# A change to a kernel

A Trainium2 kernel in raw Bass. Each change is traced through the code before it is run; then its result is given, and at the end why.

## The inputs

From the reference program:

~~~python
D_MODEL = 2048
BATCH = 1
SEQ = 256
DEPTH = 2
CHUNK = 64
EPS = 1e-6
D_MIX = D_MODEL
D_LRU = D_MIX // 2
LRU_BLOCKS = 16
LRU_BLOCK = D_LRU // LRU_BLOCKS
CONV_WIDTH = 4
LRU_C = 8.0
HEAD_DIM = 64
N_Q_HEADS = (D_MIX - D_LRU) // HEAD_DIM
N_KV_HEADS = 2
Q_PER_KV = N_Q_HEADS // N_KV_HEADS
Q_DIM = N_Q_HEADS * HEAD_DIM
KV_DIM = N_KV_HEADS * HEAD_DIM
IN_COLS = 2 * D_LRU + Q_DIM + 2 * KV_DIM
WINDOW = 128
WINDOW_CHUNKS = WINDOW // CHUNK
S5_GROUP = 16
S5_GROUPS = D_MODEL // S5_GROUP
S5_STATE = 64
D_FF = 4 * D_MODEL
N_EVEN = (DEPTH + 1) // 2
N_ODD = DEPTH // 2
NEG_INF = -1e30
kernel_name = "hybrid_rglru_swa_sink_s5_trunk"
~~~

The reference program's inputs, by name, type and shape:

~~~text
x: float32 [1, 256, 2048]
mix_norm_e: float32 [1, 2048]
w_in_e: float32 [1, 2048, 3328]
conv_w: float32 [1, 4, 1024]
conv_b: float32 [1, 1024]
lru_wa: float32 [1, 16, 64, 64]
lru_ba: float32 [1, 1024]
lru_wx: float32 [1, 16, 64, 64]
lru_bx: float32 [1, 1024]
lru_lambda: float32 [1, 1024]
q_gain: float32 [1, 64]
k_gain: float32 [1, 64]
sinks: float32 [1, 16]
w_out_e: float32 [1, 2048, 2048]
mix_norm_o: float32 [1, 2048]
s5_lam_re: float32 [1, 128, 64]
s5_lam_im: float32 [1, 128, 64]
s5_log_step: float32 [1, 128]
s5_b_re: float32 [1, 128, 64, 16]
s5_b_im: float32 [1, 128, 64, 16]
s5_c_re: float32 [1, 128, 16, 64]
s5_c_im: float32 [1, 128, 16, 64]
s5_d: float32 [1, 2048]
w_glu: float32 [1, 2048, 4096]
ffn_norm: float32 [2, 2048]
w_up: float32 [2, 2048, 8192]
w_down: float32 [2, 8192, 2048]
~~~

## The kernel

This version passes the check below. Parts that the changes do not touch are left out, as marked.

~~~python
from contextlib import ExitStack, contextmanager
import math
import concourse.bass as bass
from concourse import mybir
F32 = mybir.dt.float32
F32R = mybir.dt.float32r
ACT = mybir.ActivationFunctionType
ALU = mybir.AluOpType
AX = mybir.AxisListType
P = 128
D = 2048
L = 256
KC = D // P
EPS = 1e-6
DL = D // 2
LC = DL // P
# ... lines 17 to 26 left out
NU = KC // UK
# ... lines 28 to 44 left out
P_GT = P_XB + 4
P_OUT = P_GT + 4
P_MLP0 = P_OUT + 8
# ... lines 48 to 51 left out
GATE0 = ATT0 + 2 * LC
G_MIX0, G_MIX1, G_FF0, G_FF1, C_D, C_CW, C_CB = 0, 16, 32, 48, 64, 80, 112
# ... lines 54 to 58 left out
    def __init__(self, sem, value=0):
        self.sem, self.start, self.count, self.seen = sem, value, 0, 0
# ... lines 61 to 86 left out
def trunk_kernel(nc, x, mix_norm_e, w_in_e, conv_w, conv_b, lru_wa, lru_ba, lru_wx, lru_bx, lru_lambda,
# ... lines 88 to 91 left out
    with ctx:
        def sb(name, shape, dt=F32, on=ctx):
            return on.enter_context(nc.sbuf_tensor(name, shape, dt))
        def sem(name):
            return ctx.enter_context(nc.semaphore(name))
# ... lines 97 to 103 left out
        with ExitStack() as o:
            xc = sb("xc", [P, LC, L], on=o)
            lr = sb("lr", [P, LC, L], on=o)
# ... lines 107 to 111 left out
        A2 = sb("A2", [P, KC, 2 * L], F32R)
# ... lines 113 to 137 left out
        with ExitStack() as o:
            lt = sb("lt", [P, LC, L], on=o)
# ... lines 140 to 144 left out
        gT = sb("gT", [P, LC, L])
        wax = sb("wax", [P, 2, LC, P])
        with ExitStack() as o:
            la = sb("la", [P, LC, L], on=o)
# ... lines 149 to 153 left out
        cross = sb("cross", [P, 2, 2, L])
# ... lines 155 to 205 left out
        pair_read = sem("pair_read")
# ... lines 207 to 214 left out
        rms_var = sem("rms_var")
        rms_root = sem("rms_root")
        par_t = sem("par_t")
        par_ready = sem("par_ready")
        xt_done = sem("xt_done")
        dve_seq = sem("dve_seq")
        pool_seq = sem("pool_seq")
        s5_exp = sem("s5_exp")
        s5_arg = sem("s5_arg")
        s5_small = sem("s5_small")
        lru_sp = sem("lru_sp")
        xb_ready = sem("xb_ready")
        g_ready = sem("g_ready")
        conv_done = sem("conv_done")
# ... lines 229 to 234 stand in the diff
        lru_h = sem("lru_h")
        lru_y = sem("lru_y")
        qk_sq = sem("qk_sq")
        qk_sum = sem("qk_sum")
        qk_var = sem("qk_var")
        qk_root = sem("qk_root")
        qk_norm = sem("qk_norm")
        qk_wide = sem("qk_wide")
        q_normed = sem("q_normed")
        kd_ready = sem("kd_ready")
        v_t = sem("v_t")
        v_ready = sem("v_ready")
        scored = sem("scored")
        maxed = sem("maxed")
# ... lines 249 to 286 left out
        def steps_of(c):
            return slice(TPC * c, TPC * c + TPC)
# ... lines 289 to 307 left out
                .to_broadcast([P, TPC, 2, NC4])
        def sin_of(c):
            return slot[:, c % NSLOT, S_SIN:S_ALL].rearrange("p (t k n) -> p t k n", t=TPC, k=2)
        root18 = pb[0:NH, 0].rearrange("p n q -> p (n q)")[:, 0:L]
        def out_unit(u):
            return (u // 2, 2 + u % 2) if u < 8 else (u % 4, (u - 8) // 4)
        def out_banks(p):
            b = 2 * ((P_OUT + p) % 2)
            return ps[:, b:b + 2, :] if p < 2 else px[:, 2 * (p - 2):2 * (p - 2) + 2, :]
        def squares_of(j, c):
            return pt[:, j % 2].rearrange("p n q -> p (n q)")[:, c * L:c * L + L]
        def wide_root(half):
            return px[:, half // 2, (half % 2) * L:(half % 2) * L + L]
        def out_before(j):
            return {6: range(5), 7: range(5, 6), 8: range(6, 8)}[j]
# ... lines 323 to 329 stand in the diff
            for j in range(first):
                body(j, j % 2)
            mid = (n_pairs - first - last) // 2
            if mid:
                with trips(eng, mid, *per_pair) as i:
                    body(i * 2 + first, 0)
                    body(i * 2 + (first + 1), 1)
            for j in range(n_pairs - last, n_pairs):
                body(j, j % 2)
        @block.sync
        def _(sp):
            def load_pair(g, wide, row0, col0, turn=0):
                for s in range(NU):
                    if not (isinstance(g, int) and g == 0):
                        sp.wait_ge(lo_split, (g - 1) * NU + (s + 1))
                    src = wide[bass.ds(row0 + (s + turn) % NU * UK * P, UK * P), bass.ds(col0, TW)]
# ... lines 346 to 373 left out
            for k, w in enumerate((lru_wa, lru_wx)):
                for h in range(2):
                    half = slice(64 * h, 64 * h + 64)
# ... lines 377 to 381 left out
            for u in range(4 * NU):
                p, s = out_unit(u)
                sp.wait_ge(lo_split, P_OUT * NU + u - NU + 1)
                src = w_out[s * UK * P:(s + 1) * UK * P, p * TW:(p + 1) * TW]
                sp.dma_start(raw[:, u % NU], src.rearrange("(c p) n -> p c n", p=P)).then_inc(landed[u % NU], 16)
            for j in range(4, 8):
                load_pair(P_OUT + j, w_out, 0, j * TW)
# ... lines 389 to 441 left out
        def _(pe):
# ... lines 443 to 456 left out
            def first_unit(u):
                s, h = divmod(u, 2)
                pe.wait_ge(lo_split, u + 1)
                pe.wait_ge(a1_ready, 2 * (s + 1))
                for t in range(2):
                    for c in range(UK):
                        k = s * UK + c
                        cols = slice(t * P, t * P + P)
                        wide = lambda: mm(ps[:, 2 * h + t, :], Wh[:, u % NU, c, cols], A1[:, k, :],
                                          start=(k == 0), stop=(k == KC - 1))
                        half = lambda: mm(ps[:, 2 * h + t, 0:L], Wl[:, u % NU, c, cols], A1[:, k, 0:L],
                                          start=False, stop=False)
                        if k == KC - 1:
                            half()
                            last = wide()
                        else:
# ... lines 473 to 481 stand in the diff
                    if ready is not None:
                        pe.wait_ge(ready, base + per_unit * (s + 1))
                    for t in range(2):
                        for c in range(UK):
                            n = s * UK + c
                            k = (n + turn * UK) % KC
                            cols = slice(t * P, t * P + P)
                            wide = lambda: mm(ps[:, b + t, :], Wh[:, s, c, cols], A[:, k, :],
                                              start=(n == 0), stop=(n == KC - 1))
                            half = lambda: mm(ps[:, b + t, 0:L], Wl[:, s, c, cols], A[:, k, 0:L],
                                              start=False, stop=False)
                            if n == KC - 1:
                                half()
                                last = wide()
                            else:
                                wide()
                                last = half()
                    last.then_inc(unit_done, 1)
                    if beside:
                        beside(s)
# ... lines 502 to 505 left out
            def phase(g0, n, A, **ready):
                def body(j, d):
                    pair(j + g0, (g0 + d) % 2, A, **ready)
                double_pairs(pe, n, body)
# ... lines 510 to 549 left out
            pair(2, 0, A1)
            head_sums(0)
            head_sums(1)
            for g in range(3, P_XB):
                pair(g, g % 2, A1)
# ... lines 555 to 563 left out
            def scores(i):
# ... lines 565 to 569 left out
                for n in range(NCH):
                    for h in range(2):
                        half = slice(64 * h, 64 * h + 64)
# ... lines 573 to 606 left out
            def beside(n):
                if n == SLOT_SUM:
                    head_sums(4)
                    values()
                if n == SLOT_WIDE:
                    pe.wait_ge(qk_norm, 1)
                    pe.wait_ge(zeroed, 2)
                    pe.wait_ge(v_ready, 1)
                    widen(LC, 7)
                    for i in range(LC - 1):
                        last = widen(i, i)
                    last.then_inc(qk_wide, 1)
                if n == SLOT_Q:
                    pe.wait_ge(kd_ready, 1)
                    widen(LC - 1, 7).then_inc(qk_wide, 1)
                i, odd = divmod(n - ATT0, 2)
                if not odd and 0 <= i < LC:
                    scores(i)
                if not odd and 0 <= i - 2 < LC:
                    transpose_probs(i - 2)
                if odd and 0 <= i - 2 < LC:
                    weigh_values(i - 2)
                if 0 <= n - GATE0 < LC:
                    gates(n - GATE0)
            for g in range(P_XB, P_OUT):
                pair(g, g % 2, A1, beside=lambda s: beside((g - P_XB) * NU + s))
            for u in range(4 * NU):
                p, s = out_unit(u)
                if u == 0:
                    pe.wait_ge(pair_read, P_OUT - 1)
                if u == 2:
                    pe.wait_ge(pair_read, P_OUT)
# ... lines 639 to 641 left out
                    pe.wait_ge(p_copied, LC)
                pe.wait_ge(lo_split, P_OUT * NU + u + 1)
                pe.wait_ge(a2_ready, {2: 4, 3: 8, 0: 12, 1: 16}[s])
                for t in range(2):
                    for c in range(UK):
                        k = s * UK + c
                        cols = slice(t * P, t * P + P)
                        start, stop = (s, c) == (2, 0), (s, c) == (1, UK - 1)
                        wide = lambda: mm(out_banks(p)[:, t, :], Wh[:, u % NU, c, cols], A2[:, k, :], start=start, stop=stop)
                        half = lambda: mm(out_banks(p)[:, t, 0:L], Wl[:, u % NU, c, cols], A2[:, k, 0:L],
                                          start=False, stop=False)
                        if stop:
                            half()
                            last = wide()
                        else:
# ... lines 657 to 663 stand in the diff
                if c >= 1:
                    pe.wait_ge(ct_ready, c)
                for k in range(2):
                    for g in range(2):
                        last = mm(ct_bank()[64 * g:64 * g + 64, k, :], craw[:, k, c, :], identg[:, g], start=True, stop=True)
                last.then_inc(ct_mm, 1)
            def s5_b_rows(c):
                pe.wait_ge(bp_ready, c + 1)
                if c >= 1:
                    pe.wait_ge(win_ready, c)
                for t in range(TPC):
                    for k in range(2):
                        for g in range(2):
                            own = slice(64 * g, 64 * g + 64)
                            n = (2 * t + k) * HD
# ... lines 679 to 681 left out
            def s5_kernels(c):
# ... lines 683 to 685 left out
                for t in range(TPC):
                    for k in range(2):
                        for g in range(2):
                            own = slice(64 * g, 64 * g + 64)
# ... lines 690 to 699 left out
            def mlp(g0, a1_at, a1_unit, a2_at, norm, last_hook=None, hook=None):
                def up(j, d, q=0, quarter0=True):
                    pair(q * 16 + j + g0, (g0 + d) % 2, A1, a1_ready, a1_at, a1_unit)
                    if quarter0 and isinstance(j, int) and j == 0:
                        channel_sum(norm)
                def down(j, d, q=0):
                    pair(q * 16 + j + (g0 + 8), (g0 + d) % 2, A2, a2_ready, q * 8 + a2_at, 2)
# ... lines 707 to 714 left out
                else:
                    double_pairs(pe, 8, up, first=2)
                    double_pairs(pe, 8, down)
                    with pe.Fori(1, QTR - 1) as q:
                        double_pairs(pe, 8, lambda j, d: up(j, d, q, False))
                        double_pairs(pe, 8, lambda j, d: down(j, d, q))
                double_pairs(pe, 8, lambda j, d: up(j, d, QTR - 1, False))
                def last_down(j, d):
                    if last_hook and isinstance(j, int):
                        last_hook(j)
                    down(j, d, QTR - 1)
                double_pairs(pe, 8, last_down, last=2 if last_hook else 0)
            mlp(P_MLP0, 8, 2, 16, 2, hook=prepare)
            def s5_in(c):
# ... lines 729 to 732 left out
                for t in range(TPC):
                    for k in range(2):
                        for g in range(2):
                            own = slice(64 * g, 64 * g + 64)
# ... lines 737 to 740 left out
            def s5_out(c):
                pe.wait_ge(s5_p, c + 1)
                if c >= 1:
                    pe.wait_ge(s5_ge, c)
                direct = slot[:, c % NSLOT, S_DIR:S_COS].rearrange("p (t n) -> p t n", t=TPC)
                for t in range(TPC):
                    for g in range(2):
                        own = slice(64 * g, 64 * g + 64)
                        mm(y_bank()[own, t, :], direct[own, t], us2[own, c % 4, t, :], start=True, stop=False)
                    for k, w, m in ((0, 0, 0), (0, 1, 1), (1, 1, 0), (1, 0, 1)):
                        for g in range(2):
                            own = slice(64 * g, 64 * g + 64)
                            n = S_OUT + (2 * t + k) * HD
                            last = mm(y_bank()[own, t, :], slot[own, c % NSLOT, n:n + HD], pp[own, c % 2, w, t, m, 0:NC4],
                                      start=False, stop=((k, m) == (1, 1)))
                last.then_inc(s5_y, 1)
            channel_sum(3)
            pe.wait_ge(rms_var, 3)
            def glu_piece(n):
                u, t = divmod(n, 2)
                s, d = glu_unit(u)
                if n == 0:
                    pe.wait_ge(pair_read, P_GLU)
# ... lines 764 to 766 left out
                for c in range(UK):
                    k = s * UK + c
                    cols = slice(t * P, t * P + P)
                    wide = lambda: mm(ps[:, 2 * d + t, :], Wh[:, u % NU, c, cols], A2[:, k, :],
                                      start=(k == 0), stop=(k == KC - 1))
                    half = lambda: mm(ps[:, 2 * d + t, 0:L], Wl[:, u % NU, c, cols], A2[:, k, 0:L],
                                      start=False, stop=False)
                    if k == KC - 1:
                        half()
                        last = wide()
                    else:
                        wide()
                        last = half()
                if t == 1:
                    last.then_inc(unit_done, 1)
# ... lines 782 to 790 stand in the diff
            s5_out(KC - 1)
            for n in range(9, 4 * NU):
                glu_piece(n)
            phase(P_GLU + 2, 14, A2)
            def frames_major(i):
                pe.wait_ge(x_final, 73 + i)
                if i >= 2:
                    pe.wait_ge(out_c, i - 1)
                for a in range(2):
                    for c in range(2):
                        last = nc.tensor.transpose(px[:, i % 2, (2 * a + c) * P:(2 * a + c + 1) * P],
                                                   xT[:, 2 * i + c, a * P:a * P + P], ident[:, :])
                last.then_inc(out_t, 1)
            def finished(j):
                for i in out_before(j):
# ... lines 806 to 809 left out
        def _(act):
# ... lines 811 to 819 left out
            def split(g, s):
                act.wait_ge(landed[s], (g + 1) * 16)
                if not (isinstance(g, int) and g == 0):
                    act.wait_ge(unit_done, (g - 1) * NU + (s + 1))
                fn(Wh[:, s], raw[:, s], ACT.Copy).then_inc(hi_split, 1)
            def cross_terms(d, banks=None):
                banks = ps[:, 2 * d:2 * d + 2, :] if banks is None else banks
                fn(cross[:, d], banks[:, :, L:2 * L], ACT.Copy).then_inc(crossed, 1)
            def pair(g, d, nxt=True, before=None, beside=None):
                if nxt:
                    for s in range(NU):
                        split(g + 1, s)
                        if beside:
                            beside(s)
                if before:
                    before()
                act.wait_ge(unit_done, (g + 1) * NU)
                cross_terms(d)
# ... lines 838 to 841 left out
            def operand_from_x(j, col):
                xf.wait(act)
                for c in range(2):
                    last = fn(A1[:, bass.ds(j * 2 + c, 1), 0:L], xT[:, bass.ds(j * 2 + c, 1), :], ACT.Copy,
                              scale=gain(j * 2 + (col + c)))
                hi.inc(last)
            act.wait_ge(gain_ready, 1)
            for i in range(KC // 2):
# ... lines 850 to 855 left out
                if i % 2 == 1:
                    for u in (i - 1, i):
                        split(u // NU, u % NU)
            for a in range(2):
                if a:
                    act.wait_ge(x_squares, a)
                fn(la.rearrange("p c t -> p (c t)"), xin[:, a, :], ACT.Square, accum_out=xsq[:, a:a + 1]).then_inc(x_squares, 1)
            split(2, 0)
            split(2, 1)
            act.wait_ge(unit_done, 2 * NU - 1)
            cross_terms(0)
            split(2, 2)
            act.wait_ge(unit_done, 2 * NU)
            cross_terms(1)
            split(2, 3)
# ... lines 871 to 873 left out
            pair(2, 0)
# ... lines 875 to 880 left out
            pair(3, 1)
            pair(4, 0)
# ... lines 883 to 898 left out
            def attended(i):
# ... lines 900 to 902 left out
                hi.inc(fn(A2[:, LC + i, 0:L], px[:, 3, 0:L], ACT.Copy))
            def gate_tanh(c):
                act.wait_ge(gates_sg, c + 1)
                fn(lt[:, c], lr[:, c], ACT.Tanh, scale=ls[:, 4, c:c + 1])
            def gates(c):
                act.wait_ge(gates_mm, c + 1)
                fn(lr[:, c], px[:, c % 2, 0:L], ACT.Sigmoid, bias=pcol2[:, C_BA + c:C_BA + c + 1])
                fn(li[:, c], px[:, c % 2, L:2 * L], ACT.Sigmoid, bias=pcol2[:, C_BX + c:C_BX + c + 1])\
                    .then_inc(gates_sg, 1)
            def beside(n):
                if n == SLOT_ROOT:
                    act.wait_ge(qk_var, 1)
                    fn(root18[:, :], nv[0:NH, :], ACT.Sqrt).then_inc(qk_root, 1)
                if n == SLOT_Q:
                    act.wait_ge(kd_ready, 1)
                    act.dma_start(kd[64:P, 0, :], kvT[0:64, 0, :]).then_inc(kd_loaded, 16)
                    act.dma_start(kd[0:64, 1, :], kvT[64:P, 0, :]).then_inc(kd_loaded, 16)
                i, odd = divmod(n - ATT0, 2)
                if odd and 0 <= i < LC:
                    softmax_exp(i)
                if not odd and 0 <= i - 2 < LC:
                    copy_probs(i - 2)
                if odd and 0 <= i - 2 < LC:
                    attended(i - 2)
                if 0 <= n - GATE0 < LC:
                    if n == GATE0:
                        act.wait_ge(lru_sp, 1)
                    else:
                        gate_tanh(n - GATE0 - 1)
# ... lines 932 to 937 stand in the diff
                pair(g, g % 2, beside=lambda s: beside((g - P_XB) * NU + s))
            def out_split(u):
                split(P_OUT + u // NU, u % NU)
            def decay_root(h):
                act.wait_ge(lru_m2, h + 1)
                fn(lt[:, 4 * h:4 * h + 4], lt[:, 4 * h:4 * h + 4], ACT.Sqrt).then_inc(lru_m, 1)
            def lru_high(h):
                act.wait_ge(lru_u, LC)
                for c in range(4 * h, 4 * h + 4):
                    act.wait_ge(lru_y, c + 1)
                    hi.inc(fn(A2[:, c, 0:L], gT[:, c], ACT.Copy))
            out_split(4)
            decay_root(0)
            out_split(5)
            decay_root(1)
            out_split(6)
            act.wait_ge(g_ready, 4)
            for c in range(0, LC, 4):
                fn(gT[:, c:c + 4], gT[:, c:c + 4], ACT.Gelu_apprx_tanh).then_inc(lru_h, 1)
            out_split(7)
            lru_high(0)
            out_split(8)
            out_split(9)
            lru_high(1)
            for u in range(10, 16):
                out_split(u)
            for p in range(4):
# ... lines 965 to 971 stand in the diff
            double_pairs(act, 4, out_pair, (hi, 2), (xf, 2))
            def store_frames(j):
                for i in out_before(j):
                    act.wait_ge(out_t, i + 1)
                    fn(xin.rearrange("p a (i d) -> p a i d", i=8)[:, :, i, :],
                       px[:, i % 2, :].rearrange("p (a d) -> p a d", a=2), ACT.Copy).then_inc(out_c, 1)
            def mlp(g0, final, hook=None, last_hook=None):
                def up(j, d, q=0, quarter0=True, beside=None):
                    pair(q * 16 + j + g0, (g0 + d) % 2, beside=beside,
                         before=rms if quarter0 and isinstance(j, int) and j == 0 else None)
                    hid.wait(act)
                    c = (g0 + d) % 2
                    hi.inc(fn(A2[:, bass.ds(j * 2, 2), 0:L], cross[:, c], ACT.Copy))
                def down(j, d, q=0, nxt=True, beside=None):
                    pair(q * 16 + j + (g0 + 8), (g0 + d) % 2, nxt=nxt, beside=beside)
                if hook:
                    for q in range(QTR - 1):
                        for j in range(8):
                            up(j, j % 2, q, q == 0, beside=lambda s: hook(q * 16 + j, s))
                        for j in range(8):
                            down(j, j % 2, q, beside=lambda s: hook(q * 16 + 8 + j, s))
                else:
                    double_pairs(act, 8, up, (hi, 2), (hid, 2), first=2)
                    double_pairs(act, 8, down)
                    with trips(act, QTR - 2, (hi, 8), (hid, 8)) as q:
                        double_pairs(act, 8, lambda j, d: up(j, d, q + 1, False), (hi, 2), (hid, 2))
                        double_pairs(act, 8, lambda j, d: down(j, d, q + 1))
                double_pairs(act, 8, lambda j, d: up(j, d, QTR - 1, False), (hi, 2), (hid, 2))
                xf.skip(8 * (QTR - 1))
                if not final:
                    for j in range(8):
                        down(j, j % 2, QTR - 1, beside=lambda s: last_hook(j, s))
                    last_hook(8, 2)
                else:
                    def last_down(j, d):
                        if isinstance(j, int):
                            store_frames(j)
                        down(j, d, QTR - 1, nxt=not (isinstance(j, int) and j == 7))
                    double_pairs(act, 8, last_down, last=2)
# ... lines 1011 to 1058 left out
            def s5_high(c):
                act.wait_ge(y_loaded[c % 3], 16 * (c // 3 + 1))
                fn(A2[:, c, 0:L], yt[:, c % 3, :], ACT.Copy).then_inc(s5_hi, 1)
# ... lines 1062 to 1064 left out
            for c in range(KC):
# ... lines 1066 to 1070 left out
                if c in (9, 11, 13):
                    split(P_GLU + 1, (c - 9) // 2)
            s5_high(KC - 3)
            split(P_GLU + 1, 3)
# ... lines 1075 to 1077 left out
            def glu_gate(j, c):
                act.wait_ge(pair_read, j + (P_GLU + 1))
                gate.inc(fn(cross[:, c], cross[:, c], ACT.Sigmoid))
# ... lines 1081 to 1085 left out
            def glu(j, d):
                c = (P_GLU + d) % 2
                pair(j + P_GLU, c)
                if d == 1:
                    glu_gate(j, c)
            split(P_GLU + 2, 0)
            split(P_GLU + 2, 1)
            act.wait_ge(unit_done, (P_GLU + 2) * NU - 1)
            cross_terms(P_GLU % 2)
            split(P_GLU + 2, 2)
            act.wait_ge(unit_done, (P_GLU + 2) * NU)
            cross_terms((P_GLU + 1) % 2)
            split(P_GLU + 2, 3)
# ... lines 1099 to 1104 left out
        def _(dve):
            tt, ts, stt = nc.vector.tensor_tensor, nc.vector.tensor_scalar, nc.vector.scalar_tensor_tensor
# ... lines 1107 to 1111 left out
            def link(ins):
                seq.inc(ins)
                seq.again(dve)
            def split(g, s):
                dve.wait_ge(hi_split, g * NU + (s + 1))
                tt(Wl[:, s], raw[:, s], Wh[:, s].bitcast(F32), ALU.subtract).then_inc(lo_split, 1)
# ... lines 1118 to 1133 left out
            for i in range(KC // 2):
# ... lines 1135 to 1137 left out
                for c in range(2):
                    k = 2 * i + c
                    last = stt(A1[:, k, L:2 * L], src[:, c], gain(G_MIX0 + k), A1[:, k, 0:L].bitcast(F32),
                               ALU.mult, ALU.subtract)
                last.then_inc(a1_ready, 1)
                if i % 2 == 1:
                    for u in (i - 1, i):
                        split(u // NU, u % NU)
            def inv_root(v, r, w, done=None):
# ... lines 1147 to 1150 left out
                if done is None:
# ... lines 1152 to 1159 left out
            rs2 = rs[:, :].unsqueeze(1).to_broadcast([P, 2, L])
            def pair(g, d, nxt=True, before=None, beside=None, dest=None):
                if nxt:
                    for s in range(NU):
                        split(g + 1, s)
                        if beside:
                            beside(s)
                if before:
                    before()
                evict(g, d, dest)
            def evict(g, d, dest=None, banks=None):
                dve.wait_ge(crossed, g + 1)
                banks = ps[:, 2 * d:2 * d + 2, :] if banks is None else banks
                tt(cross[:, d] if dest is None else dest, banks[:, :, 0:L], cross[:, d], ALU.add).then_inc(pair_read, 1)
                dve.wait_ge(pair_read, g + 1)
            def projection(g, d, dest, **kw):
                pair(g, d, **kw)
                link(tt(dest, cross[:, d], rs2, ALU.mult))
            def residual(j, d):
                xs = xT[:, bass.ds(j * 2, 2), :]
                tt(xs, xs, cross[:, d], ALU.add).then_inc(x_final, 1)
            def operand_from_x(j, col):
                hi.wait(dve)
                for c in range(2):
                    k = bass.ds(j + c, 1)
                    last = stt(A1[:, k, L:2 * L], xT[:, k, :], gain(j + (col + c)), A1[:, k, 0:L].bitcast(F32),
                               ALU.mult, ALU.subtract)
                last.then_inc(a1_ready, 1)
# ... lines 1188 to 1193 left out
            def s5_arguments(part):
                if part == 0:
# ... lines 1196 to 1200 left out
                    for out_, turn in ((s2, 0.0), (c2, 0.25)):
                        link(ts(tmp, hb, TWO_PI_INV, turn, ALU.mult, ALU.add))
                        link(ts(tmp, tmp, MAGIC, None, ALU.add))
                        link(ts(tmp, tmp, -MAGIC, None, ALU.add))
                        link(stt(out_, tmp, -PI_HI, hb, ALU.mult, ALU.add))
                        link(stt(out_, tmp, -PI_MID, out_, ALU.mult, ALU.add))
                        link(stt(out_, tmp, -PI_LO, out_, ALU.mult, ALU.add))
                        link(ts(out_, out_, 2.0 * math.pi * turn, None, ALU.add))
# ... lines 1209 to 1212 left out
            def softplus(part):
# ... lines 1214 to 1222 left out
                if part == 1:
                    link(tt(S[4], S[4], S[2], ALU.mult))
                    link(ts(S[5], pcol2[:, C_LAM:C_LAM + LC], -1.0, 0.0, ALU.mult, ALU.max))
                    link(stt(S[4], S[4], 2.0, S[5], ALU.mult, ALU.add))
                    link(ts(S[4], S[4], LRU_C, None, ALU.mult))
                    ts(S[5], S[4], -1.0, None, ALU.mult).then_inc(lru_sp, 1)
            def s5_coefficients(part):
# ... lines 1230 to 1237 left out
                if part == 1:
                    link(ts(em1, ea, -1.0, None, ALU.add))
                    link(stt(t1, t1, 2.0, em1, ALU.mult, ALU.subtract))
# ... lines 1241 to 1253 left out
                if part == 3:
                    link(stt(rot1[:, 1, :], sinb, 2.0, cosb, ALU.mult, ALU.mult))
                    link(tt(rot4[:, 0, :], rot1[:, 1, :], rot1[:, 1, :], ALU.mult))
                    link(ts(rot4[:, 0, :], rot4[:, 0, :], -2.0, 1.0, ALU.mult, ALU.add))
                    link(stt(rot4[:, 1, :], rot1[:, 1, :], 2.0, rot1[:, 0, :], ALU.mult, ALU.mult))
# ... lines 1259 to 1287 left out
            split(2, 0)
            split(2, 1)
            evict(0, 0, qT[:, 0:2])
            parameters()
            split(2, 2)
            evict(1, 1, qT[:, 2:4])
            split(2, 3)
# ... lines 1295 to 1298 left out
            projection(2, 0, qT[:, 4:6, :], beside=s5_arguments)
# ... lines 1300 to 1302 left out
            projection(P_KV, 0, kvT[:, :, :], beside=s5_coefficients)
# ... lines 1304 to 1320 left out
            def attended(i):
                hi.wait(dve)
                tt(A2[:, LC + i, L:2 * L], px[:, 3, 0:L], A2[:, LC + i, 0:L].bitcast(F32), ALU.subtract)\
                    .then_inc(a2_ready, 1)
            def normed(i, half):
                return stt(qT[:, i], qT[:, i], pcol2[:, C_QG:C_QG + 1], wide_root(half), ALU.mult, ALU.mult)
            def beside(n):
                if n < 2:
                    s5_coefficients(4 + n)
                if n in (7, 9):
                    softplus((n - 7) // 2)
                if n == SLOT_SUM:
                    dve.wait_ge(qk_sum, 5)
                    ts(nv[0:NH, :], px[0:NH, 3, L:2 * L], 1.0 / HD, EPS, ALU.mult, ALU.add).then_inc(qk_var, 1)
                    dve.wait_ge(v_t, 1)
                    nc.vector.tensor_copy(vw[:, :, :], px[:, 2, 0:3 * P].rearrange("p (w n) -> p w n", w=3))\
                        .then_inc(v_ready, 1)
                if n == SLOT_INV:
                    dve.wait_ge(qk_root, 1)
                    inv_root(nv[0:NH, :], root18[:, :], nw[0:NH, :], done=qk_norm)
                if n == SLOT_WIDE:
                    dve.wait_ge(qk_wide, 1)
                    link(stt(kvT[:, 0], kvT[:, 0], pcol2[:, C_KG:C_KG + 1], wide_root(7), ALU.mult, ALU.mult))
                    normed(LC - 2, LC - 2)
                    nc.vector.tensor_copy(kd[0:64, 0, :], kvT[0:64, 0, :])
                    nc.vector.tensor_copy(kd[64:P, 1, :], kvT[64:P, 0, :]).then_inc(kd_ready, 1)
                    normed(0, 0)
                    normed(1, 1).then_inc(q_normed, 1)
                    for i in range(2, 4):
                        last = normed(i, i)
                    last.then_inc(q_normed, 1)
                if n == SLOT_Q:
                    for i in range(4, LC - 2):
                        normed(i, i)
                if n == SLOT_Q + 1:
                    dve.wait_ge(qk_wide, 2)
                    normed(LC - 1, 7).then_inc(q_normed, 1)
                i, odd = divmod(n - ATT0, 2)
                if not odd and 0 <= i < LC:
                    softmax_max(i)
                if odd and 0 <= i - 1 < LC:
# ... lines 1362 to 1380 stand in the diff
                dve.wait_ge(lru_u, 4 * h + 4)
                link(tt(li[:, c], li[:, c], lt[:, c], ALU.mult))
            def lru_scan(h):
                for k in range(4 * h, 4 * h + 4):
                    last = nc.vector.tensor_tensor_scan(la[:, k], lr[:, k], li[:, k], 0.0, ALU.mult, ALU.add)
                link(last)
            def lru_gated(h):
                dve.wait_ge(lru_h, h + 1)
                for k in range(4 * h, 4 * h + 4):
                    tt(gT[:, k], gT[:, k], la[:, k], ALU.mult).then_inc(lru_y, 1)
            def lru_low(h):
# ... lines 1392 to 1419 stand in the diff
                residual(j + 4, c)
                operand_from_x(j * 2 + 8, G_FF0)
            double_pairs(dve, 4, out_pair, (hi, 2))
            def mlp(g0, final, hook=None):
                def up(j, d, q=0, quarter0=True, beside=None):
                    c = (g0 + d) % 2
                    pair(q * 16 + j + g0, c, beside=beside,
                         before=rms if quarter0 and isinstance(j, int) and j == 0 else None)
                    link(tt(cross[:, c], cross[:, c], rs2, ALU.mult))
                    stt(cross[:, c], cross[:, c], 0.0, cross[:, c], ALU.max, ALU.mult).then_inc(hid_ready, 1)
                    hi.wait(dve)
                    k = bass.ds(j * 2, 2)
                    tt(A2[:, k, L:2 * L], cross[:, c], A2[:, k, 0:L].bitcast(F32), ALU.subtract).then_inc(a2_ready, 1)
                def down(j, d, q=0, nxt=True, beside=None):
                    c = (g0 + d) % 2
                    pair(q * 16 + j + (g0 + 8), c, nxt=nxt, beside=beside)
                    residual(j, c)
                if hook:
                    for q in range(QTR - 1):
                        for j in range(8):
                            up(j, j % 2, q, q == 0, beside=lambda s: hook(q * 16 + j, s))
                        for j in range(8):
                            down(j, j % 2, q, beside=lambda s: hook(q * 16 + 8 + j, s))
                else:
                    double_pairs(dve, 8, up, (hi, 2), (seq, 2), first=2)
                    double_pairs(dve, 8, down)
                    with trips(dve, QTR - 2, (hi, 8), (seq, 8)) as q:
                        double_pairs(dve, 8, lambda j, d: up(j, d, q + 1, False), (hi, 2), (seq, 2))
                        double_pairs(dve, 8, lambda j, d: down(j, d, q + 1))
                double_pairs(dve, 8, lambda j, d: up(j, d, QTR - 1, False), (hi, 2), (seq, 2))
                double_pairs(dve, 8, lambda j, d: down(j, d, QTR - 1,
                                                       nxt=not (final and isinstance(j, int) and j == 7)), last=2)
# ... lines 1452 to 1459 left out
            for j in range(CT):
# ... lines 1461 to 1463 left out
                else:
                    last = stt(rss[:, :], frames, jm[:, j:j + 1], rss[:, :], ALU.mult, ALU.add)
# ... lines 1466 to 1488 left out
            for c in range(KC):
                if c in (11, 13, 15):
                    split(P_GLU + 1, (c - 11) // 2)
# ... lines 1492 to 1494 left out
            split(P_GLU + 1, 3)
            def glu_gate(j, c):
                gate.wait(dve)
                link(tt(cross[:, c], cross[:, c], cross[:, 1 - c], ALU.mult))
                xs = xT[:, bass.ds(j - 1, 2), :].rearrange("p c (n i) -> p c i n", i=CT)
                tt(xs, xs, cross[:, c].rearrange("p c (i n) -> p c i n", i=CT), ALU.add).then_inc(x_final, 1)
                operand_from_x(j - 1, G_FF1)
            def glu(j, d):
                c = (P_GLU + d) % 2
                pair(j + P_GLU, c)
                if d == 1:
                    glu_gate(j, c)
            split(P_GLU + 2, 0)
            split(P_GLU + 2, 1)
            evict(P_GLU, P_GLU % 2)
            split(P_GLU + 2, 2)
            evict(P_GLU + 1, (P_GLU + 1) % 2)
            split(P_GLU + 2, 3)
# ... lines 1513 to 1518 left out
        def _(pool):
# ... lines 1520 to 1522 left out
            def link(ins):
                seq.inc(ins)
                seq.again(pool)
# ... lines 1526 to 1530 left out
            nc.gpsimd.affine_select(out=ident[:, :], in_=ident[:, :], compare_op=ALU.not_equal, fill=1.0, base=0,
# ... lines 1532 to 1538 left out
            rows(G_FF0, ffn_norm[0], KC)
# ... lines 1540 to 1568 left out
            for j in range(4):
                c = slice(2 * j, 2 * j + 2)
                pool.wait_ge(xb_ready, j + 1)
                def column(k):
                    return pcol[:, k + 2 * j:k + 2 * j + 2].unsqueeze(2).to_broadcast([P, 2, L])
                link(tt(xc[:, c], xb[:, c, 0:L], column(C_CW), ALU.mult))
                for k in range(1, 4):
                    link(tt(sq[:, :, :], xb[:, c, k:k + L], column(C_CW + k * LC), ALU.mult))
                    link(tt(xc[:, c], xc[:, c], sq[:, :, :], ALU.add))
                tt(xc[:, c], xc[:, c], column(C_CB), ALU.add).then_inc(conv_done, 1)
            def norm_squares(count, skip):
                pool.wait_ge(rms_sum, count - 1)
                xf.skip(skip)
                zero_squares()
                with trips(pool, KC // 2, (xf, 1), (seq, 1), (sqd, 1)) as i:
                    xf.wait(pool)
                    add_squares(xT[:, bass.ds(i * 2, 2), :])
# ... lines 1586 to 1591 stand in the diff
                pool.dma_start(braw[:, k], s5_b[0].rearrange("(j g) p h -> (g p) j h", g=2)).then_inc(bc_loaded, 16)
            for k, s5_c in enumerate((s5_c_re, s5_c_im)):
                pool.dma_start(craw[:, k], s5_c[0].rearrange("g h p -> (g h) p").rearrange("(c p) n -> p c n", p=P))\
                    .then_inc(bc_loaded, 16)
            pool.wait_ge(d_zero, 1)
            pool.dma_start(dcol[CT - 1::CT, :], s5_d[0].rearrange("(t q) -> q t", q=2 * SH), allow_slow_non_contiguous=True)\
                .then_inc(d_loaded, 16)
            nc.gpsimd.memset(stg[:, :, S_DIR:S_COS], 0.0).then_inc(d_zero, 1)
            norm_squares(2, 0)
            def product(out_re, out_im, a, b):
                shape = lambda n: t4[:, n, 0:TPC].rearrange("p t h j -> p (t h j)")[:, 0:NT]
                link(tt(shape(0), a[0], b[0], ALU.mult))
                link(tt(shape(1), a[1], b[1], ALU.mult))
                link(tt(shape(2), a[0], b[1], ALU.mult))
                link(tt(shape(3), a[1], b[0], ALU.mult))
# ... lines 1607 to 1725 left out
            def s5_low(c):
                pool.wait_ge(s5_hi, c + 1)
                tt(A2[:, c, L:2 * L], yt[:, c % 3, :], A2[:, c, 0:L].bitcast(F32), ALU.subtract).then_inc(a2_ready, 1)
# ... lines 1729 to 1762 left out
~~~

## The check

Each version is built for the chip and then run in the instruction-level simulator with its race detector on. The run must end, and the outputs must be finite and agree with the reference within bounds. A version can fail by a data race, a semaphore race, a deadlock, NaN or inf, wrong values, a read of memory that it has not written, or a refusal by the build. The simulator fills memory that was never written with NaN and refuses most reads of bytes that still belong to an earlier tile.

## Change 1, to the kernel above

~~~diff
--- before.py
+++ after.py
@@ -229,6 +229,7 @@
         gates_mm = sem("gates_mm")
         gates_sg = sem("gates_sg")
         lru_u = sem("lru_u")
+        lru_sq = sem("lru_sq")
         lru_a = sem("lru_a")
         lru_m2 = sem("lru_m2")
         lru_m = sem("lru_m")
@@ -323,7 +324,7 @@
         def sum_bank(n):
             return px[:, 0 if n == 3 else 3, 0:L]
         def prepared_at(c):
-            return 2 + 43 * c // 15
+            return 4 + 41 * c // 15
         def gain(col):
             return pcol[:, bass.ds(col, 1)]
         def double_pairs(eng, n_pairs, body, *per_pair, first=0, last=0):
@@ -473,9 +474,11 @@
                             wide()
                             last = half()
                 last.then_inc(unit_done, 1)
-            def pair(g, d, A, ready=None, base=0, per_unit=0, turn=0, beside=None):
+            def pair(g, d, A, ready=None, base=0, per_unit=0, turn=0, beside=None, freed=None):
                 b = 2 * d
-                if not (isinstance(g, int) and g < 2):
+                if freed is not None:
+                    pe.wait_ge(pair_read, freed)
+                elif not (isinstance(g, int) and g < 2):
                     pe.wait_ge(pair_read, g - 1)
                 for s in range(NU):
                     pe.wait_ge(lo_split, g * NU + (s + 1))
@@ -657,7 +660,8 @@
                             wide()
                             last = half()
                 last.then_inc(unit_done, 1)
-            double_pairs(pe, 4, lambda j, d: pair(j + (P_OUT + 4), (P_OUT + d) % 2, A2))
+            for j in range(4):
+                pair(P_OUT + 4 + j, (P_OUT + j) % 2, A2, freed=P_OUT + 1 + j if j < 2 else None)
             def s5_c_columns(c):
                 if c == 0:
                     pe.wait_ge(bc_loaded, 64)
@@ -782,9 +786,9 @@
             s5_in(0)
             s5_in(1)
             for c in range(1, KC):
-                s5_out(c - 1)
                 if c + 1 < KC:
                     s5_in(c + 1)
+                s5_out(c - 1)
                 if c >= 8:
                     glu_piece(c - 8)
             glu_piece(8)
@@ -932,6 +936,7 @@
                     gates(n - GATE0)
                 if n == GATE0 + LC:
                     gate_tanh(LC - 1)
+                if n == GATE0 + LC + 1:
                     for c in range(LC):
                         fn(lr[:, c], lr[:, c], ACT.Exp, scale=ls[:, 5, c:c + 1]).then_inc(lru_a, 1)
             for g in range(P_XB, P_OUT):
@@ -965,7 +970,9 @@
                 out_split(16 + p)
                 act.wait_ge(unit_done, P_OUT * NU + 13 + p)
                 cross_terms((P_OUT + p) % 2, out_banks(p))
-                operand_from_x(p, G_FF0)
+                if p >= 1:
+                    operand_from_x(p - 1, G_FF0)
+            operand_from_x(3, G_FF0)
             def out_pair(j, d):
                 pair(j + (P_OUT + 4), (P_OUT + d) % 2)
                 operand_from_x(j + 4, G_FF0)
@@ -1362,19 +1369,25 @@
                     softmax_norm(i - 1)
                 if odd and 0 <= i - 2 < LC:
                     attended(i - 2)
-                if n == GATE0 + LC + 1:
-                    for c in range(0, LC, 4):
-                        h = slice(c, c + 4)
-                        dve.wait_ge(lru_a, c + 4)
-                        link(tt(la[:, h], lr[:, h], lr[:, h], ALU.mult))
-                        stt(lt[:, h], la[:, h], 1.0, lt[:, h], ALU.add, ALU.mult).then_inc(lru_m2, 1)
             for g in range(P_XB, P_OUT):
                 j = g - P_XB
                 dest = xb[:, 2 * j:2 * j + 2, 3:3 + L] if j < 4 else gT[:, 2 * j - 8:2 * j - 6, :]
-                pair(g, g % 2, beside=lambda s: beside(j * NU + s))
-                tt(dest, cross[:, g % 2], rs2, ALU.mult).then_inc(xb_ready if j < 4 else g_ready, 1)
+                if g < P_OUT - 1:
+                    pair(g, g % 2, beside=lambda s: beside(j * NU + s))
+                    tt(dest, cross[:, g % 2], rs2, ALU.mult).then_inc(xb_ready if j < 4 else g_ready, 1)
+            for s in range(NU):
+                split(P_OUT, s)
+                beside(7 * NU + s)
             def out_split(u):
                 split(P_OUT + u // NU, u % NU)
+            def last_gate():
+                g = P_OUT - 1
+                evict(g, g % 2)
+                tt(gT[:, LC - 2:LC, :], cross[:, g % 2], rs2, ALU.mult).then_inc(g_ready, 1)
+            def decay_gain(h):
+                c = slice(4 * h, 4 * h + 4)
+                dve.wait_ge(lru_sq, h + 1)
+                stt(lt[:, c], la[:, c], 1.0, lt[:, c], ALU.add, ALU.mult).then_inc(lru_m2, 1)
             def lru_input(h):
                 c = slice(4 * h, 4 * h + 4)
                 dve.wait_ge(lru_m, h + 1)
@@ -1392,28 +1405,34 @@
                 for c in range(4 * h, 4 * h + 4):
                     hi.wait(dve)
                     tt(A2[:, c, L:2 * L], gT[:, c], A2[:, c, 0:L].bitcast(F32), ALU.subtract).then_inc(a2_ready, 1)
+            last_gate()
+            decay_gain(0)
             out_split(4)
+            decay_gain(1)
             out_split(5)
             lru_input(0)
+            out_split(6)
             lru_scan(0)
-            out_split(6)
+            out_split(7)
             lru_gated(0)
+            lru_low(0)
+            out_split(8)
             lru_input(1)
-            out_split(7)
-            lru_low(0)
+            out_split(9)
             lru_scan(1)
-            out_split(8)
+            out_split(10)
             lru_gated(1)
-            out_split(9)
             lru_low(1)
-            for u in range(10, 16):
+            for u in range(11, 16):
                 out_split(u)
             for p in range(4):
                 out_split(16 + p)
                 c = (P_OUT + p) % 2
                 evict(P_OUT + p, c, banks=out_banks(p))
                 residual(p, c)
-                operand_from_x(p * 2, G_FF0)
+                if p >= 1:
+                    operand_from_x(p * 2 - 2, G_FF0)
+            operand_from_x(6, G_FF0)
             def out_pair(j, d):
                 c = (P_OUT + d) % 2
                 pair(j + (P_OUT + 4), c)
@@ -1586,6 +1605,9 @@
             for c in range(LC):
                 pool.wait_ge(gates_sg, c + 1)
                 tt(li[:, c], li[:, c], xc[:, c], ALU.mult).then_inc(lru_u, 1)
+            for c in range(0, LC, 4):
+                pool.wait_ge(lru_a, c + 4)
+                tt(la[:, c:c + 4], lr[:, c:c + 4], lr[:, c:c + 4], ALU.mult).then_inc(lru_sq, 1)
             pool.wait_ge(a2_ready, KC)
             nc.gpsimd.memset(dcol[:, :], 0.0).then_inc(d_zero, 1)
             for k, s5_b in enumerate((s5_b_re, s5_b_im)):
~~~

### Trace

1. The diff, hunk by hunk.
 - A new semaphore `lru_sq`.
 - `prepared_at` becomes `4 + 41 * c // 15`.
 - PE `pair` takes `freed`, an alternative `pair_read` wait.
 - The PE's last four out-projection pairs are unrolled, the first two with `freed=P_OUT + 1 + j`; `ps` banks.
 - `s5_in(c + 1)` moves ahead of `s5_out(c - 1)`.
 - ACT's `Exp` over `lr` (`lru_a`) moves one slot later.
 - ACT `operand_from_x(p)` lags one pair; `xf`, `hi`, `A1`.
 - DVE loses the decay block from `beside`, peels the last gate pair, and adds `last_gate` and `decay_gain` (`la`, `lt`, `lru_m2`).
 - The DVE recurrence steps and `out_split(u)` calls are reordered; its `operand_from_x` lags as on ACT.
 - Pool gains the squares `la = lr*lr` with `lru_sq`.

2. Is the square on Pool ordered? `pool.wait_ge(lru_a, c + 4)` waits 4, then 8; ACT increments `lru_a` once per `c`, eight in all. Pool reads `lr[:, 0:4]` after four `Exp` completions, and writes `la`, whose earlier printed writer is ACT's `Square`, ahead of `Exp` on the same FIFO. Both operands are fp32 in SBUF, so Pool may take them. `decay_gain(h)` waits `lru_sq` for 1, then 2, before reading `la`. It also reads `lt`, written by ACT's `gate_tanh`; that precedes `Exp` on ACT, so the chain `lru_a` then `lru_sq` covers it. `lru_scan` reads `lr` through the same chain. The old direct wait on `lru_a` is therefore replaced.

3. Does the moved `Exp` still get issued? Its slot is `GATE0 + LC + 1`, the slot at which the old DVE block ran. `decay_root` waits on `lru_m2`, which only that block incremented in the printed lines, so the slot lies inside the 32 slots. `gate_tanh(LC - 1)` stays one slot earlier. Issued.

4. The peeled gate pair: the loop skips `g = P_OUT - 1`, then `split(P_OUT, s)` with `beside(7 * NU + s)` runs for s = 0..3, the same splits that `pair` would run. `last_gate` evicts `P_OUT - 1` and writes `gT[:, LC - 2:LC]`, which is `2*7-8 : 2*7-6`, i.e. 6:8. It gives the fourth `g_ready`. The `crossed` wait is P_OUT, which ACT supplies after its last pair. No loss here.

5. PE `freed`: `out_banks(0)` lies in the `ps` half `P_OUT % 2`, and pair `P_OUT + 4` reuses that half. It needs eviction of P_OUT, so `pair_read >= P_OUT + 1`; j = 1 needs `P_OUT + 2`. p = 2 and 3 live in `px`. For j = 2, `g - 1 = P_OUT + 5` covers pair `P_OUT + 4`. Each eviction follows ACT's `crossed`, so both readers of the banks are done.

6. The lagged operands: does ACT's `cross_terms` overwrite `cross[:, d]` before `residual` reads it? At p = 2 ACT has finished `operand_from_x(0)` in iteration p = 1, which waits on `xf` for residual 0; at p = 3, `operand_from_x(1)`. The first `out_pair` follows `operand_from_x(2)` and `(3)`. DVE indices 0, 2, 4, then 6 match ACT's 0..3, and the `hi` order agrees.

7. The reordered recurrence. Does each DVE wait get its increment, given ACT's unchanged order? ACT's order is: `out_split(4)`, `decay_root(0)`, `out_split(5)`, `decay_root(1)`, `out_split(6)`, `g_ready` wait and gelu, `out_split(7)`, `lru_high(0)`, `out_split(8)`, `out_split(9)`, `lru_high(1)`, then `for u in range(10, 16)`.
 DVE's new order, with B = P_OUT * NU:
 - `decay_gain(0)`, then `out_split(4)`, which needs `hi_split` B+5. ACT's split 4 needs PE unit 0, whose `lo_split` B+1 was given in step 4 and whose `a2_ready` 4 comes from `attended`. Runs.
 - `decay_gain(1)`, `out_split(5)` (B+6): ACT has passed `decay_root(0)` on `lru_m2` 1. Runs.
 - `lru_input(0)` on `lru_m` 1; `out_split(6)` (B+7): ACT has passed `decay_root(1)` on `lru_m2` 2. Runs.
 - `lru_scan(0)`; `out_split(7)` (B+8): ACT has all four `g_ready`, and PE unit 3 is done. Runs.
 - `lru_gated(0)` raises `lru_y` to 4; ACT's `lru_high(0)` takes 1..4; `lru_low(0)` gets its four `hi` and brings `a2_ready` to 12.
 - `out_split(8)` (B+9), `lru_input(1)`, `out_split(9)` (B+10): ACT's splits 8 and 9 need PE units 4 and 5, which use attended columns only. Runs.
 - `lru_scan(1)`, then `out_split(10)`.

8. What meets `out_split(10)`? It is `split(P_OUT + 2, 2)`, so `dve.wait_ge(hi_split, g * NU + (s + 1))` asks for 4*(P_OUT+2)+3 = B+11. ACT's `split` gives one `hi_split` each, and after `out_split(9)` the count is B+10. The increment to B+11 is ACT's `out_split(10)`, which stands after `lru_high(1)`.
 `lru_high(1)` begins with c = 4: `act.wait_ge(lru_y, c + 1)`, so `lru_y >= 5`. `lru_y` stands at 4 after `lru_gated(0)`. The fifth comes from `lru_gated(1)`, which DVE issues only after `out_split(10)`. ACT waits for DVE at `lru_y` 5 and DVE waits for ACT at `hi_split` B+11.

9. Can anything else break the cycle? Both queues take their instructions in order; the Trainium skill describes ScalarE and VectorE queues as strict FIFO. In the printed lines `lru_y` is raised only in `lru_gated`, and `hi_split` only in ACT's `split`. The old code had `lru_gated(1)` before DVE's `out_split(9)`, so `lru_y` 8 was reached without split 10; the new code moves it past 10, while neither ACT hunk touches lines 939 to 964. The circle closes on every schedule. PE then halts too: unit 8 may run on `a2_ready` 12 and unit 9 on its split, but unit 10 lacks `lo_split` B+11.

10. Remaining places. `prepared_at(15)` is 4 + 41 = 45, equal to the old 2 + 43; `prepared_at(0)` is 4 rather than 2. Its users are left out. The `s5_in` and `s5_out` swap depends on bank helpers and waits largely left out; both come later than the stall.

11. Weighing: the Pool square, the early `freed` waits and the lagged operands all close. The crossed waits between `lru_high(1)` on ACT and `out_split(10)` on DVE are certain and are met in the first layer's output projection, ahead of the S5 changes. The forecast is a deadlock.

Verdict before the run: it deadlocks (chance of passing: 2 in 100).

### Result

The version deadlocked.

~~~text
DeadlockException: Deadlock detected!
simulate(): machine quiescent with 22 timeline(s) still parked — deadlock:
  core 0 I-10317: parked on SemWait { wait: SyncWait { sync_type: semaphore, id: 171, ant_name: Some("lru_y"), wait_mode: sem_ge_imm, wait_value: Some(5), wait_reg: None }, receive_overhead_ns: 8 }
  core 0 I-13133: parked on SemWait { wait: SyncWait { sync_type: semaphore, id: 136, ant_name: Some("hi_split"), wait_mode: sem_ge_imm, wait_value: Some(63), wait_reg: None }, receive_overhead_ns: 7 }
[cut]
~~~

## Trying a fix

Step 8 found it: ACT is parked on `lru_y` 5 in `lru_high(1)`, DVE on `hi_split` 63, B+11 in `out_split(10)`. A repair must uncross them; issuing ACT's split 10 before `lru_high(1)` keeps the changed DVE order.

~~~diff
--- before.py
+++ after.py
@@ -964,6 +964,7 @@
             out_split(8)
             out_split(9)
+            out_split(10)
             lru_high(1)
-            for u in range(10, 16):
+            for u in range(11, 16):
                 out_split(u)
             for p in range(4):
~~~

ACT's split 10 needs PE unit 6, which uses attended columns only, and DVE's sixth split, already issued. It gives `hi_split` B+11, so DVE reaches `lru_gated(1)` and `lru_y` 5 to 8 follow. The count and order of the `hi` increments stay the same. The remaining risk is a later fault that the stall hid: the swapped `s5_in` and `s5_out`, or `prepared_at`, whose helpers are partly left out. A pass is likely. Chance of passing: 82 in 100.

The patched version passed the check.

The pass confirms that the patch cures the fault; it was not run on a chip. It gives up ACT's old place for `lru_high(1)`, now behind split 10 and so behind PE unit 6. Moving DVE's `lru_gated(1)` ahead of `out_split(10)` would, by the code, also serve (not run), at the cost of part of the change. The forecast's "DVE's sixth split" is `out_split(6)`, the seventh.

## Why change 1 failed

The deciding rule, from the code and the skill's strict FIFO for ScalarE and VectorE, is that an increment behind a blocked wait on its own queue cannot arrive. Before the change DVE issued `lru_gated(1)` ahead of `out_split(9)`, so it asked for no split that ACT still held behind `lru_high(1)`. A chip would hang on the same two waits (not run).

The trace in hindsight. The forecast was right, and steps 8 and 9 decided it. Step 9's remark that PE stops at unit 10 agrees with the code, though the printed part of the message does not name that wait.

Step 10 left the users of `prepared_at` and the helpers of the `s5_in` swap open because their lines are wholly or partly left out. The failing run stopped before the swap. The patched version passed with both edits kept, so they did not fail the simulator check; that says nothing of a chip.

To carry over. When one engine's steps are reordered against another engine's unchanged list, walk both queues together, with any third queue that a wait leads to: for each wait, check that the supplying increment does not stand behind a wait that needs something later on the first queue, as `out_split(10)` and `lru_gated(1)` did here.
